# A change to a kernel

A Trainium2 kernel in Tile. Each change is traced through the code before it is run; then its result is given, and at the end why.

## The inputs

From the reference program:

~~~python
D_MODEL = 1024
BATCH = 1
SEQ = 1024
DEPTH = 1
DEC_BATCH = 8
DEC_SEQ = 1
PAST_LEN = 8192
PAGE_SIZE = 128
S5_WIDTH = D_MODEL // 2
S5_GROUP = 16
S5_GROUPS = S5_WIDTH // S5_GROUP
S5_STATE = 64
DT_MIN = 1e-3
DT_MAX = 1e-1
RWKV_HEAD = 64
RWKV_WIDTH = D_MODEL // 2
RWKV_HEADS = RWKV_WIDTH // RWKV_HEAD
W_LORA = 64
A_LORA = 64
G_LORA = 128
N_SHIFT = 3 * RWKV_WIDTH + W_LORA + A_LORA + G_LORA
RWKV_SPLITS = (RWKV_WIDTH, 2 * RWKV_WIDTH, 3 * RWKV_WIDTH, 3 * RWKV_WIDTH + W_LORA, 3 * RWKV_WIDTH + W_LORA + A_LORA)
N_IN = S5_WIDTH + N_SHIFT + 2 * D_MODEL
D_FF = 128 * ((8 * D_MODEL // 3 + 127) // 128)
N_MOD = 9
NORM_EPS = 1e-6
GN_EPS = 64e-5
kernel_name = 'hybrid_s5_rwkv7_macaron_adaln_step'
_first_inputs = setup_inputs
_narrow_inputs = setup_inputs
~~~

The reference program's inputs, by name, type and shape:

~~~text
x_prompt: float32 [1, 1024, 1024]
x_sample: float32 [8, 1, 1024]
c_prompt: float32 [1, 1024]
c_sample: float32 [8, 1024]
state_s5_re: float32 [8, 32, 64]
state_s5_im: float32 [8, 32, 64]
state_wkv: float32 [8, 8, 64, 64]
state_shift: float32 [8, 1792]
w_ada: float32 [1024, 9216]
b_ada: float32 [9216]
g_ffn1: float32 [1024]
g_mix: float32 [1024]
g_ffn2: float32 [1024]
g_final: float32 [1024]
ffn1_w1: float32 [1024, 2816]
ffn1_w3: float32 [1024, 2816]
ffn1_w2: float32 [2816, 1024]
ffn2_w1: float32 [1024, 2816]
ffn2_w3: float32 [1024, 2816]
ffn2_w2: float32 [2816, 1024]
w_in: float32 [1024, 4352]
mu_shift: float32 [1792]
s5_lam_re: float32 [32, 64]
s5_lam_im: float32 [32, 64]
s5_log_dt: float32 [32]
s5_b_re: float32 [32, 64, 16]
s5_b_im: float32 [32, 64, 16]
s5_c_re: float32 [32, 16, 64]
s5_c_im: float32 [32, 16, 64]
s5_d: float32 [512]
s5_glu_v: float32 [512, 1024]
s5_glu_g: float32 [512, 1024]
rwkv_w0: float32 [512]
rwkv_w2: float32 [64, 512]
rwkv_a0: float32 [512]
rwkv_a2: float32 [64, 512]
rwkv_g2: float32 [128, 512]
rwkv_k_k: float32 [512]
rwkv_k_a: float32 [512]
rwkv_r_k: float32 [8, 64]
rwkv_ln_w: float32 [512]
rwkv_ln_b: float32 [512]
rwkv_proj: float32 [512, 1024]
w_out: float32 [1024, 1024]
~~~

## The kernel

This version passes the check below. Parts that the changes do not touch are left out, as marked.

~~~python
import math
from contextlib import ExitStack
import numpy as np
import concourse.bacc as bacc
import concourse.bass as bass
import concourse.tile as tile
from concourse import mybir
from concourse.bass_utils import run_bass_kernel_spmd
F32 = mybir.dt.float32
F32R = mybir.dt.float32r
I32 = mybir.dt.int32
U32 = mybir.dt.uint32
AF = mybir.ActivationFunctionType
ALU = mybir.AluOpType
AX = mybir.AxisListType
PSUM = bass.MemoryType.PSUM
DRAM = bass.MemoryType.DRAM
P = 128
D = 1024
KD = D // P
NP = 1024
NB = 8
T = NP + NB
CH = T // 3
LP = NP - 2 * CH
FF = 2816
NF = FF // P
NORM_EPS = 1e-6
GN_EPS = 64e-5
HS = (slice(0, 64), slice(64, 128))
CF = (("ident", P), ("ones", P), ("bones", P), ("su", 64), ("ui", 64), ("up", P), ("i64", 64))
CF_W = sum(w for _, w in CF)
def host_consts():
# ... lines 34 to 43 left out
        "ui": r % 64 <= c64,
        "up": np.concatenate([up(4), up(5)], axis=1),
        "i64": m == c64,
    }
    cf = np.concatenate([d[n].astype(np.float32) for n, _ in CF], axis=1)
    return np.ascontiguousarray(cf)
def cs(c):
    return slice(c * CH, (c + 1) * CH)
class Net:
    def __init__(self, tc, ins, outs, ctx):
        self.tc = tc
        self.nc = tc.nc
        self.i = ins
        self.o = outs
        self.io = {**ins, **outs}
        self.ctx = ctx
        self.n = 0
        self.gates = {}
    def nm(self, s):
        self.n += 1
        return f"{s}_{self.n}"
    def pool(self, ctx, name, bufs=1, space=None, side=None):
        kw = dict(name=name, bufs=bufs)
        if space is not None:
            kw["space"] = space
        if space is not DRAM:
            kw["reuse_waits"] = "tile"
        if side is not None:
            kw["side"] = side
        return ctx.enter_context(self.tc.tile_pool(**kw))
    def t(self, pool, shape, tag, dt=F32, bufs=None):
        kw = {} if bufs is None else {"bufs": bufs}
        return pool.tile(list(shape), dt, name=self.nm(tag), tag=tag, **kw)
    def consts(self):
        nc = self.nc
        self.cp = self.pool(self.ctx, "const")
        cp = self.cp
        cf = self.t(cp, [P, CF_W], "cf")
        nc.scalar.dma_start(cf, self.i["k_cf"])
        o = 0
# ... lines 84 to 89 left out
        self.ones, self.ident = self.k["ones"], self.k["ident"]
        eps = self.t(cp, [P, 3], "eps")
        nc.vector.memset(eps[:, 2:3], 0.0)
        nc.vector.memset(eps[:, 0:1], NORM_EPS)
        nc.vector.memset(eps[:, 1:2], GN_EPS)
        self.eps = eps
    def split(self, hi, lo, src):
        nc = self.nc
        nc.scalar.copy(hi, src)
        nc.vector.tensor_sub(lo, src, hi.bitcast(F32))
    def wload(self, *srcs, pool=None):
        nc = self.nc
        wp, (nr, nw) = pool or self.wp
        shape = [P] + list(srcs[0].shape[1:])
        n = shape[1]
        if len(srcs) > 1:
            shape[1] *= len(srcs)
        raw = self.t(wp, shape, "wr", bufs=nr)
        hi = self.t(wp, shape, "wh", F32R, bufs=nw)
        lo = self.t(wp, shape, "wl", F32R, bufs=nw)
        for q, src in enumerate(srcs):
            nc.sync.dma_start(raw if len(srcs) == 1 else raw[:, q * n:(q + 1) * n], src)
        self.split(hi, lo, raw)
        return hi, lo
    def wcols(self, w, j, n=P):
        return self.wload(w[:, j * n:(j + 1) * n].rearrange("(k p) f -> p k f", p=P))
    def dense(self, terms, c, tag="mm", cols=None):
        nc = self.nc
        cols = cs(c) if cols is None else cols
        n = cols.stop - cols.start
        pt = self.t(self.pp, [P, n], tag)
        last = len(terms) - 1
        for q, (wh, wl, xh, xl) in enumerate(terms):
            nc.tensor.matmul(pt, wh, xh[:, cols], start=q == 0, stop=False)
            nc.tensor.matmul(pt, wh, xl[:, cols], start=False, stop=False)
            nc.tensor.matmul(pt, wl, xh[:, cols], start=False, stop=q == last)
        return pt
    def tr(self, out, in_):
        k = in_.shape[0]
        self.nc.tensor.transpose(out, in_, self.ident[:k, :k])
    def ada_init(self, sp):
        nc, cp = self.nc, self.cp
        c9 = self.t(sp, [9, D], "c9")
        nc.scalar.dma_start(c9[0:1, :], self.i["c_prompt"])
        nc.scalar.dma_start(c9[1:9, :], self.i["c_sample"])
        nc.scalar.activation(c9, c9, AF.Silu)
        ba = self.t(sp, [72, P], "ba")
        nc.scalar.dma_start(ba, self.i["b_ada"].rearrange("(m p) -> m p", p=P))
        gn = self.t(sp, [32, P], "gn")
        for q, g in enumerate(("g_ffn1", "g_mix", "g_ffn2", "g_final")):
            nc.scalar.dma_start(gn[8 * q:8 * q + 8, :], self.i[g].rearrange("(m p) -> m p", p=P))
        cT = self.t(cp, [P, KD, 32], "cT")
        nc.vector.memset(cT, 0.0)
        pt = self.t(self.pp, [P, KD, 9], "mm")
        for k in range(KD):
            self.tr(pt[:, k, :], c9[:, k * P:(k + 1) * P])
        nc.vector.tensor_copy(cT[:, :, 0:9], pt)
        self.cT = cT
        pt = self.t(self.pp, [P, 104], "mm")
        self.tr(pt[:, 0:72], ba)
        self.tr(pt[:, 72:104], gn)
        vb = self.t(cp, [P, 104], "vb")
        nc.vector.tensor_copy(vb, pt)
        self.bada = vb[:, 0:72]
        self.gn = vb[:, 72:104]
        self.mod = self.t(cp, [P, 72, 9], "mod")
    def ada_steps(self, strips, pool):
        nc = self.nc
        w = self.i["w_ada"]
        ng = len(strips)
        pt = self.t(self.pp, [P, 512], "ada")
        for k in range(KD):
            for g, c0 in enumerate(strips):
                wt = self.t(pool, [P, 512], "wada")
                nc.sync.dma_start(wt, w[k * P:(k + 1) * P, c0:c0 + 512])
                nc.tensor.matmul(pt[32 * g:32 * g + 32, :], self.cT[:, k, :], wt, start=k == 0, stop=k == KD - 1)
            if k < KD - 1:
                yield
        m = 32 * ng
        row = self.t(pool, [P, 512], "adarow", bufs=1)
        nc.vector.tensor_copy(row[:m], pt[:m])
        pq = self.t(self.pp, [P, 4, P], "ada")
        for q in range(4):
            self.tr(pq[:, q, :m], row[:m, q * P:(q + 1) * P])
        for g, c0 in enumerate(strips):
            m0 = c0 // P
            nc.vector.tensor_add(
                self.mod[:, m0:m0 + 4, :], pq[:, :, 32 * g:32 * g + 9],
                self.bada[:, m0:m0 + 4].unsqueeze(2).to_broadcast([P, 4, 9]))
        yield
    def norm_params(self, q, a, ks):
        nc = self.nc
        n = ks.stop - ks.start
        sc = self.mod[:, 24 * q + 8 + ks.start:24 * q + 8 + ks.stop, :]
        nc.vector.scalar_tensor_tensor(
            a[:, ks, :], sc, 1.0, self.gn[:, 8 * q + ks.start:8 * q + ks.stop].unsqueeze(2).to_broadcast([P, n, 9]),
            op0=ALU.add, op1=ALU.mult)
    def gate_params(self, q, mul):
        nc = self.nc
        if q not in self.gates:
            g = self.gates[q] = self.t(self.cp, [P, 8, 9], f"modG{q}")
            nc.vector.tensor_scalar(g, self.mod[:, 24 * q + 16:24 * q + 24, :], mul, None, op0=ALU.mult)
        return self.gates[q]
    def rsqrt(self, pt, scale, eps_col, pool, floor=None, n=CH, m=P, tmp=None):
        nc = self.nc
        sfx = "" if n == CH else str(n)
        v = self.t(pool, [P, n], "rs_v" + sfx, bufs=1 if tmp is None else 2)[:m]
        y, a = (self.t(pool, [P, n], tmp or tag + sfx, bufs=1 if tmp is None else 3)[:m] for tag in ("rs_y", "rs_a"))
        if floor is None:
            e = self.eps[:m, eps_col:eps_col + 1]
            nc.vector.tensor_scalar(v, pt, scale, e, op0=ALU.mult, op1=ALU.add)
        else:
            nc.vector.tensor_scalar(v, pt, floor, None, op0=ALU.max)
        nc.scalar.activation(y, v, AF.Abs_reciprocal_sqrt)
        nc.vector.tensor_mul(a, y, y)
        nc.vector.scalar_tensor_tensor(a, a, -0.5, v, op0=ALU.mult, op1=ALU.mult)
        nc.vector.scalar_tensor_tensor(v, a, 1.5, y, op0=ALU.add, op1=ALU.mult)
        return v
    def rstd_chunk(self, h, c, pool, tag="mm"):
        nc = self.nc
        acc = [None, None]
        for k in range(KD):
            sq = self.t(pool, [P, CH], "ss_sq" if k > 1 else f"ss_{k}", bufs=3 if k > 1 else 1)
            nc.scalar.activation(sq, h[k][:, cs(c)], AF.Square)
            if k < 2:
                acc[k] = sq
            else:
                nc.gpsimd.tensor_add(acc[k % 2], acc[k % 2], sq)
        pt = self.t(self.pp, [P, CH], tag)
        for z in range(2):
            nc.tensor.matmul(pt, self.ones, acc[z], start=z == 0, stop=z == 1)
        return self.rsqrt(pt, 1.0 / D, 0, pool, tmp="ss_sq")
    def norm_apply(self, h, q, c, rs, xh, xl, pool, a):
        nc, v = self.nc, self.nc.vector
        sh = self.mod[:, 24 * q:24 * q + 8, :]
        n = LP if c == 2 else CH
        for k in range(KD):
            t = self.t(pool, [P, CH], "nm_t", bufs=3)
            x = h[k][:, cs(c)]
            hi, lo = xh[k][:, cs(c)], xl[k][:, cs(c)]
            if k % 2:
                nc.gpsimd.tensor_mul(t[:, :n], x[:, :n], rs[:, :n])
                nc.scalar.activation(hi[:, :n], t[:, :n], AF.Identity, scale=a[:, k, 0:1], bias=sh[:, k, 0:1])
                v.tensor_scalar(t[:, :n], t[:, :n], a[:, k, 0:1], sh[:, k, 0:1], op0=ALU.mult, op1=ALU.add)
                v.tensor_sub(lo[:, :n], t[:, :n], hi[:, :n].bitcast(F32))
            else:
                v.scalar_tensor_tensor(t[:, :n], x[:, :n], a[:, k, 0:1], rs[:, :n], op0=ALU.mult, op1=ALU.mult)
                nc.scalar.activation(hi[:, :n], t[:, :n], AF.Identity, bias=sh[:, k, 0:1])
                v.scalar_tensor_tensor(lo[:, :n], t[:, :n], sh[:, k, 0:1], hi[:, :n].bitcast(F32),
                                       op0=ALU.add, op1=ALU.subtract)
            if c == 2:
                nc.gpsimd.tensor_mul(t[:, n:], x[:, n:], rs[:, n:])
                nc.gpsimd.tensor_mul(t[:, n:], t[:, n:], a[:, k, 1:9])
                nc.gpsimd.tensor_add(t[:, n:], t[:, n:], sh[:, k, 1:9])
                self.split(hi[:, n:], lo[:, n:], t[:, n:])
    def norm_steps(self, h, q, pool):
        a = self.t(self.cp, [P, 8, 9], f"modA{q}")
        self.norm_params(q, a, slice(0, 8))
        rs = {}
        def scale(c, tag):
            rs[c] = self.rstd_chunk(h, c, pool, tag)
        return scale, lambda c, xh, xl: self.norm_apply(h, q, c, rs.pop(c), xh, xl, pool, a)
    def resid(self, h, hin, pt, g, d, c):
        nc = self.nc
        np_ = LP if c == 2 else CH
        c0 = c * CH
        nc.vector.scalar_tensor_tensor(
            h[d][:, c0:c0 + np_], pt[:, :np_], g[:, d, 0:1], hin[d][:, c0:c0 + np_],
            op0=ALU.mult, op1=ALU.add)
        if c == 2:
            tm = self.t(self.cp, [P, NB], "resid_s", bufs=4)
            nc.vector.tensor_mul(tm, pt[:, LP:], g[:, d, 1:9])
            nc.vector.tensor_add(h[d][:, NP:], tm, hin[d][:, NP:])
    def ffn(self, h, q, w1, w3, w2, xh, xl, gp, groups, hooks=None, wp2=None, wide=None):
        nc = self.nc
        def hidden(a1, a3, gh, gl, c):
            p1 = self.dense([(a1[0][:, k], a1[1][:, k], xh[k], xl[k]) for k in range(KD)], c)
            p3 = self.dense([(a3[0][:, k], a3[1][:, k], xh[k], xl[k]) for k in range(KD)], c)
            s = self.t(gp, [P, CH], "silu", bufs=2)
            nc.scalar.activation(s, p1, AF.Silu)
            nc.vector.tensor_mul(s, s, p3)
            self.split(gh[:, cs(c)], gl[:, cs(c)], s)
            if hooks is not None:
                next(hooks, None)
        def out(b, gt, c):
            g = self.gate_params(q, 0.5)
            for d in range(KD):
                ds_ = slice(d * P, (d + 1) * P)
                p2 = self.dense([(b[e][0][:, ds_], b[e][1][:, ds_], *gt[e]) for e in range(len(gt))], c)
                self.resid(h, h, p2, g, d, c)
        tiles = lambda: [self.t(gp, [P, T], tg, F32R, bufs=3) for tg in ("gh", "gl")]
        load2 = lambda fs: [self.wload(w2[f * P:(f + 1) * P, :], pool=wp2) for f in fs]
        for fs in groups:
            gt = []
            if wide is None or "H" in wide:
                for f in fs:
                    a1, a3 = self.wcols(w1, f), self.wcols(w3, f)
                    gt.append(tiles())
                    for c in range(3):
                        hidden(a1, a3, *gt[-1], c)
            else:
                aw = [(self.wcols(w1, f), self.wcols(w3, f)) for f in fs]
                gt = [tiles() for _ in fs]
            b = None
            for step in wide or ("O0", "O1", "O2"):
                if callable(step):
                    step()
                elif step[0] == "O":
                    b = b or load2(fs)
                    out(b, gt, int(step[1]))
                elif step != "H":
                    for a, g in zip(aw, gt):
                        hidden(*a, *g, int(step[1]))
    def load_x(self, h, g, pool):
        nc = self.nc
        xt = []
        n = 3 if g < 2 else 2
        for j in range(n):
            x = self.t(pool, [P, D], "xin", bufs=3)
            r0 = (3 * g + j) * P
            nc.sync.dma_start(x, self.i["x_prompt"][0, r0:r0 + P, :])
            xt.append(x)
        m = n * P
        if g == 2:
            xs = self.t(pool, [NB, D], "xin", bufs=3)
            nc.sync.dma_start(xs, self.i["x_sample"].rearrange("b s d -> (b s) d"))
            xt.append(xs)
            m += NB
        for k in range(KD):
            pt = self.t(self.pp, [P, 3 * P], "mm")
            for j, x in enumerate(xt):
                self.tr(pt[:, j * P:j * P + x.shape[0]], x[:, k * P:(k + 1) * P])
            dst = h[k][:, 3 * g * P:3 * g * P + m]
            if k % 2:
                nc.vector.tensor_copy(dst, pt[:, :m])
            else:
                nc.scalar.copy(dst, pt[:, :m])
    def final_out(self, h, tiles, pool, gf):
        nc, v = self.nc, self.nc.vector
        for tt in tiles:
            n = NB if tt == 8 else P
            tok = slice(tt * P, tt * P + n)
            ps = self.t(self.pp, [P, 1], "sm")[:n]
            for k in range(KD):
                sq = self.t(pool, [P, P], "f_sq", bufs=4)[:, :n]
                nc.scalar.activation(sq, h[k][:, tok], AF.Square)
                nc.tensor.matmul(ps, sq, self.ones[:, 0:1], start=k == 0, stop=k == KD - 1)
            y = self.t(pool, [P, D], "yout", bufs=2)[:n]
            pts = []
            for half in range(2):
                pt = self.t(self.pp, [P, 4, P], "mm")[:n]
                for j in range(4):
                    self.tr(pt[:, j, :], h[half * 4 + j][:, tok])
                pts.append(pt.rearrange("p j t -> p (j t)"))
            rs = self.rsqrt(ps, 1.0 / D, 0, pool, n=1, m=n)
            for half in range(2):
                fs = slice(512 * half, 512 * half + 512)
                v.scalar_tensor_tensor(y[:, fs], pts[half], rs, gf[:n, fs], op0=ALU.mult, op1=ALU.mult)
            dst = self.o["y_sample"].rearrange("b s d -> (b s) d") if tt == 8 else self.o["y_prompt"][0, tok, :]
            nc.sync.dma_start(dst, y)
    def exp_small(self, out, x, pool, n):
# ... lines 351 to 390 left out
    def cmul(self, ore, oim, are, aim, bre, bim, t1, eng=None):
        e = eng or self.nc.vector
        e.tensor_mul(ore, are, bre)
        e.tensor_mul(t1, aim, bim)
        e.tensor_sub(ore, ore, t1)
        e.tensor_mul(oim, are, bim)
        e.tensor_mul(t1, aim, bre)
        e.tensor_add(oim, oim, t1)
    def s5_prep(self, sp):
        nc, cp, i = self.nc, self.cp, self.i
        v = nc.vector
        self.sBp = self.t(self.dp, [P, 16, 2, P], "s5_bp")
        self.sCP = self.t(self.dp, [P, 16, 2, 9, 16], "s5_cp")
        self.sTab = self.t(self.dp, [P, 16, 2, P], "s5_tab")
        self.sK = self.t(self.dp, [16, 32, 240], "s5_k")
        lb = self.t(cp, [P, 2, 16], "s5_lb")
        mag8 = self.t(cp, [P, 16], "s5_mag8")
        self.s5_lb, self.s5_mag8 = lb, mag8
        raw = self.t(sp, [16, 3, P], "raw")
        nc.sync.dma_start(raw[:, 0, :], i["s5_lam_re"].rearrange("(gp g2) n -> gp (g2 n)", g2=2))
        nc.sync.dma_start(raw[:, 1, :], i["s5_lam_im"].rearrange("(gp g2) n -> gp (g2 n)", g2=2))
        ld = self.t(sp, [16, 2], "ld")
        nc.sync.dma_start(ld, i["s5_log_dt"].rearrange("(gp g2) -> gp g2", g2=2))
        v.tensor_copy(raw[:, 2, :].rearrange("p (g n) -> p g n", g=2), ld.unsqueeze(2).to_broadcast([16, 2, 64]))
        pt = self.t(self.pp, [P, 3, 16], "ada")
        for q in range(3):
            self.tr(pt[:, q, :], raw[:, q, :])
# ... lines 418 to 465 left out
        bsrc = self.t(sp, [P, 2, 16, 16], "bsrc")
        for z, nm in enumerate(("s5_b_re", "s5_b_im")):
            nc.sync.dma_start(bsrc[:, z], i[nm].rearrange("(gp g2) n c -> (g2 n) gp c", g2=2))
        bb = self.t(sp, [P, 2, 16, 16], "bb")
        tb = self.t(sp, [P, 16, 16], "tb")
        bc = lambda a: a.unsqueeze(2).to_broadcast([P, 16, 16])
        self.cmul(bb[:, 0], bb[:, 1], bc(kre), bc(kim), bsrc[:, 0], bsrc[:, 1], tb)
        cT = self.t(sp, [P, 2, 16, 16], "cTs")
        for z, nm in enumerate(("s5_c_re", "s5_c_im")):
            src = i[nm].rearrange("g c n -> (g c) n")
            for qd in range(4):
                craw = self.t(sp, [P, 64], "craw", bufs=2)
                nc.sync.dma_start(craw, src[qd * P:(qd + 1) * P, :])
                pc = self.t(self.pp, [P, 4, 16], "ada")
                for g2 in range(2):
                    sel = self.ident.rearrange("p (gp g2 c) -> p g2 gp c", g2=2, c=16)[:, g2]
                    nc.tensor.matmul(pc[64 * g2:64 * g2 + 64], craw, sel, start=True, stop=True)
                v.tensor_copy(cT[:, z, qd * 4:qd * 4 + 4, :], pc)
        zer = self.t(sp, [16, 2, 112], "zer")
        v.memset(zer, 0.0)
        yield
        for g in range(16):
# ... lines 488 to 493 left out
            bo = self.t(sp, [P, 2, P], "bo")
            pc = self.t(self.pp, [P, 2, P], "ada")
            for z in range(2):
                self.tr(pc[:, z, :], bp[:, z].rearrange("p s c -> p (s c)"))
# ... lines 498 to 507 left out
            for g2 in range(2):
                pk = self.t(self.pp, [16, P], "ada")
                rows = slice(64 * g2, 64 * g2 + 64)
                for z in range(2):
                    nc.tensor.matmul(pk, bb[rows, z, g, :],
# ... lines 513 to 527 left out
    def s5_quarter(self, qd, X, Xs, us, Z, h0, zs, dbc, pool, tag):
# ... lines 529 to 550 left out
        S = self.t(pool, [P, 4, 2, 144], "q_S")
        for gp in range(4):
# ... lines 553 to 558 left out
        R = self.t(pool, [P, 4, 2, P], "q_R")
# ... lines 560 to 568 left out
        for gp in range(4):
# ... lines 570 to 572 left out
        H = self.t(pool, [P, 4, 2, P + 1], "q_H")
# ... lines 574 to 618 left out
    def s5_mix(self, X, usT, zout, pool, tag="mm"):
# ... lines 620 to 625 left out
        for z, nm in enumerate(("state_s5_re", "state_s5_im")):
# ... lines 627 to 646 left out
        Z = self.t(pool, [P, 8, 512], "s5_Z", bufs=1)
# ... lines 648 to 672 left out
        for q, nm in enumerate(("rwkv_w0", "rwkv_a0", "rwkv_k_k", "rwkv_k_a", "rwkv_ln_w", "rwkv_ln_b")):
# ... lines 674 to 695 left out
    def rw_lora(self, wad, gd):
        nc = self.nc
        nc.scalar.activation(wad[0:64, :], wad[0:64, :], AF.Tanh)
        nc.scalar.activation(gd, gd, AF.Sigmoid)
        self.wad, self.sgd = wad, gd
    @staticmethod
    def inv_half(x, h):
        return x.rearrange("(j h r) -> j h r", j=4, h=2)[:, h, 0:4096].rearrange("j (p c) -> p j c", c=64)
    @staticmethod
    def inv_diag(x):
        return x.rearrange("(q r) -> q r", r=1040)[:, 0:1024].rearrange("q (t s) -> q t s", s=64)[:, :, 0:16]
# ... lines 707 to 709 left out
        nc.scalar.activation(sw, sw, AF.Tanh, scale=0.5 * math.exp(-0.5))
# ... lines 711 to 740 left out
        def scan(dst):
            def f(e, r):
                v.memset(dst[:, :, 0:1], 1.0)
                v.tensor_mul(dst[:, :, 1:65], c3(e), c3(r))
                for c in range(4):
                    v.tensor_tensor_scan(dst[:, c, 1:65], dst[:, c, 1:65], zero, 1.0, op0=ALU.mult, op1=ALU.add)
            return f
        self.rw_decay(sw, new("pt"), new("pr"), ((-1.0, scan(Dp)), (1.0, scan(inv))))
        sq = new("pt")
        nc.scalar.activation(sq, kf, AF.Square, scale=col("kk"))
# ... lines 751 to 759 left out
    def rw_solve(self, n, q, pool):
        nc, v, gp = self.nc, self.nc.vector, self.nc.gpsimd
# ... lines 762 to 767 left out
        R = self.t(pool, [P, 4, 2, 64], "R", bufs=2)
        W = self.t(pool, [P, 4, 2, 2, 64], "W", bufs=3)
# ... lines 770 to 781 left out
        rs = self.t(pool, [P, 4, 64], "rs", bufs=3)
# ... lines 783 to 813 left out
        X, Y = (self.t(pool, [P, 4, 64], tag, bufs=2) for tag in ("Xs", "Ys"))
# ... lines 815 to 823 left out
    def rw_quad(self, n, q, sv, pool):
# ... lines 825 to 839 left out
        WS = self.t(pool, [P, 4, P], "WS", bufs=2)
# ... lines 841 to 844 left out
        SUV = self.t(pool, [P, 4, 2, 2, 64], "SUV", bufs=2)
# ... lines 846 to 853 left out
        X, Y = sv["X"], sv["Y"]
        i64 = self.k["i64"].unsqueeze(1).to_broadcast([P, 4, 64])
        def prod(l, r, to=HS):
            pt = self.t(self.pp, [P, 4, 64], "qd")
            for j in range(4):
                for hs, t in zip(HS, to):
                    nc.tensor.matmul(pt[t, j], l[hs, j], r[hs, j], start=True, stop=True)
            return pt
        for z in range(2):
            Pm = self.t(pool, [P, 4, 64], "Pm")
            v.tensor_add(Pm, prod(sv["Au"][z], X), i64)
            if z == 0:
                X2 = self.t(pool, [P, 4, 64], "X2")
                nc.scalar.copy(X2, prod(Y, Pm))
                X = X2
            Y2 = self.t(pool, [P, 4, 64], f"Y{z}", bufs=1 + z)
            nc.scalar.copy(Y2, prod(Pm, Y, opp if z else HS))
            Y = Y2
# ... lines 872 to 874 left out
        py = [self.t(self.pp, [P, 2, 64], f"y{h}") for h in range(2)]
        pc = self.t(self.pp, [P, 8, 64], "ch")
        mm = nc.tensor.matmul
        SUV, W, WS, Y, rs = (m[x] for x in ("SUV", "W", "WS", "Y", "rs"))
# ... lines 879 to 903 left out
        s1 = self.t(pool, [P, 2, 2], "t_s1")
# ... lines 905 to 930 left out
        def quad(n):
            mq[n] = self.rw_quad(n, q.pop(n), sv.pop(n), pool)
            if n % 4 == 0:
                for h, hs in enumerate(HS):
                    v.memset(mq[n]["SUV"][hs, 0, h, 0], 0.0)
# ... lines 936 to 962 left out
    def rw_sample(self, pool, tag="mm"):
        nc, v = self.nc, self.nc.vector
        smp = slice(NP, T)
        sm = self.t(pool, [P, 12, NB, 4], "sm", bufs=1)
# ... lines 967 to 971 left out
        st = lambda nm: self.io[nm].rearrange("b h i j -> (b h) (i j)")
        S = []
# ... lines 974 to 990 left out
        v.tensor_add(b, perm(pt[:, 1]), bc("a0"))
# ... lines 992 to 1018 left out
        for ib in range(2):
            si = S[ib]
            i16 = slice(16 * ib, 16 * ib + 16)
            row = lambda q: vec[:, q].unsqueeze(1).to_broadcast([P, 16, 64])
            col = lambda x: x.unsqueeze(2).to_broadcast([P, 16, 64])
# ... lines 1024 to 1032 left out
            for ih, hs in enumerate(HS):
                c0 = 2048 * ih + 1024 * ib
                nc.sync.dma_start(st("wkv_sample")[:, c0:c0 + 1024], si[hs].rearrange("p i j -> p (i j)"))
            v.tensor_mul(x, si, row(4))
            v.reduce_sum(yr[:, i16], x, axis=AX.X)
# ... lines 1038 to 1047 left out
        pt = ps([P, NB, 4])
        nc.tensor.matmul(fl(pt), self.k["bones"], fl(tmp), start=True, stop=True)
        v.tensor_mul(bon, pt, vv)
        pt = ps([P, NB, 4])
        nc.tensor.matmul(fl(pt), self.k["bones"], fl(y), start=True, stop=True)
        v.scalar_tensor_tensor(y, pt, -1.0 / 64, y, op0=ALU.mult, op1=ALU.add)
        v.tensor_mul(tmp, y, y)
        pt = ps([P, 32])
        nc.tensor.matmul(pt, self.k["bones"], fl(tmp), start=True, stop=True)
        v.tensor_mul(fl(y), fl(y), self.rsqrt(pt, 1.0 / 64, 1, pool, n=32))
        v.tensor_mul(y, y, bc("lnw"))
# ... lines 1059 to 1061 left out
        for p in range(4):
            nc.tensor.matmul(pt[:, p], self.g2w[:, p * P:(p + 1) * P], self.sgd[:, smp], start=True, stop=True)
        yt = self.t(pool, [P, 4, NB], "smt", bufs=1)
        v.tensor_mul(yt, perm(y), pt)
        for p in range(4):
            nc.sync.dma_start(self.sO[p][:, smp], yt[:, p])
    def mix_init(self, pool, sp):
        nc, v, i = self.nc, self.nc.vector, self.i
        mu = self.t(pool, [P, 14], "mu")
        shT = self.t(pool, [P, 14, NB], "shT")
        last = self.t(pool, [P, 14, 9], "last")
        self.mu, self.shT, self.last = mu, shT, last
        self.edge = self.t(pool, [P, 14], "edge")
        rows = self.t(sp, [14, P], "mu_rows")
        nc.scalar.dma_start(rows, i["mu_shift"].rearrange("(j c) -> j c", c=P))
        sh = self.t(sp, [NB * 14, P], "sh_rows")
        nc.scalar.dma_start(sh, i["state_shift"].rearrange("b (j c) -> (b j) c", c=P))
        pt = self.t(self.pp, [P, (NB + 1) * 14], "ada")
        self.tr(pt[:, 0:14 * NB], sh)
        self.tr(pt[:, 14 * NB:], rows)
        v.tensor_copy(mu, pt[:, 14 * NB:])
        v.tensor_copy(shT, pt[:, 0:14 * NB].rearrange("p (b j) -> p j b", j=14))
    def rwkv_tiles(self, js, xh, xl, pool, dst=None, after=None):
        nc, v = self.nc, self.nc.vector
        ws = [self.wcols(self.i["w_in"], 4 + j) for j in js]
        for c in range(3):
            for j, w in zip(js, ws):
                pt = self.dense([(w[0][:, k], w[1][:, k], xh[k], xl[k]) for k in range(KD)], c)
                cur = self.t(pool, [P, CH + 1], "gate")
                if c == 0:
                    v.memset(cur[:, 0:1], 0.0)
                else:
                    v.tensor_copy(cur[:, 0:1], self.edge[:, j:j + 1])
                nc.scalar.copy(cur[:, 1:], pt)
                if c < 2:
                    v.tensor_copy(self.edge[:, j:j + 1], cur[:, CH:])
                to = (dst or {}).get(j)
                d = self.t(pool, [P, CH + 1], "gate")[:, 0:CH] if to is None else to[:, cs(c)]
                n = LP if c == 2 else CH
                v.tensor_sub(d[:, 0:n], cur[:, 0:n], cur[:, 1:n + 1])
                if c == 2:
                    v.tensor_sub(d[:, LP:], self.shT[:, j, :], cur[:, LP + 1:])
                    v.tensor_copy(self.last[:, j, :], cur[:, LP:])
                v.scalar_tensor_tensor(d, d, self.mu[:, j:j + 1], cur[:, 1:], op0=ALU.mult, op1=ALU.add)
                if to is None:
                    nc.sync.dma_start(self.sMix[j][:, cs(c)], d)
            if after is not None:
                after(c)
    def shift_out(self, pool):
        nc = self.nc
        for j in range(0, 14, 2):
            so = self.t(pool, [P, CH + 1], "gate")[0:9, 0:256]
            pt = self.t(self.pp, [9, 2, P], "mm")
            for q in range(2):
                self.tr(pt[:, q, :], self.last[:, j + q, :])
            nc.scalar.copy(so.rearrange("b (j c) -> b j c", c=P), pt)
            nc.sync.dma_start(self.o["shift_prompt"][:, j * P:(j + 2) * P], so[0:1])
            nc.sync.dma_start(self.o["shift_sample"][:, j * P:(j + 2) * P], so[1:9])
    def s5_in(self, xh, xl, X, usT, pool):
# ... lines 1121 to 1126 left out
        def proj(cols):
            pt = self.t(self.pp, [P, 512], "mm")
            for k in range(KD):
                a, b = xh[k][:, cols], xl[k][:, cols]
                nc.tensor.matmul(pt, a, ws[k][0], start=k == 0, stop=False)
                nc.tensor.matmul(pt, a, ws[k][1], start=False, stop=False)
                nc.tensor.matmul(pt, b, ws[k][0], start=False, stop=k == KD - 1)
            return pt
        for s in range(8):
            pt = proj(slice(s, NP, 8))
            nc.scalar.copy(X[:, :, s, :], pt.rearrange("p (g c) -> p g c", c=16))
        pt = proj(slice(T - P, T))
        us = self.t(pool, [P, 512], "s5_us", bufs=1)
        v.tensor_copy(us, pt)
        pq = self.t(self.pp, [P, 4, P], "mm")
        for ct in range(4):
            self.tr(pq[:, ct, :], us[:, ct * P:(ct + 1) * P])
        v.tensor_copy(usT, pq[:, :, P - NB:])
    def gate_tile(self, j, xh, xl, pool):
        nc = self.nc
        w = self.wcols(self.i["w_in"], 18 + j)
        for c in range(3):
            pt = self.dense([(w[0][:, k], w[1][:, k], xh[k], xl[k]) for k in range(KD)], c)
            g = self.t(pool, [P, CH + 1], "gate")[:, 0:CH]
            nc.scalar.activation(g, pt, AF.Sigmoid)
            nc.sync.dma_start(self.sGate[j][:, cs(c)], g)
    def glu_tile(self, d, z, pool):
        nc, v = self.nc, self.nc.vector
        col = lambda nm: self.i[nm][:, d * P:(d + 1) * P].rearrange("(k p) f -> p k f", p=P)
        hi, lo = self.wload(col("s5_glu_v"), col("s5_glu_g"))
        for c in range(3):
# ... lines 1158 to 1166 left out
    def merge(self, h, o, mtile, pool, wp2, after):
        nc, v = self.nc, self.nc.vector
        g = self.gate_params(1, 1.0)
        for grp in range(4):
            ms = []
            ds2 = (2 * grp, 2 * grp + 1)
            for d in ds2:
                hi, lo = self.wload(self.i["rwkv_proj"][:, d * P:(d + 1) * P].rearrange("(k p) f -> p k f", p=P))
                mh, ml = mtile(d), mtile(d)
                for c in range(3):
# ... lines 1177 to 1181 left out
                    v.tensor_add(gb, gb, m5)
                    self.split(mh[:, cs(c)], ml[:, cs(c)], gb)
                ms.append((mh, ml))
            b = [self.wload(self.i["w_out"][d * P:(d + 1) * P, :], pool=wp2) for d in ds2]
            for c in range(3):
                for d in range(KD):
                    ds_ = slice(d * P, (d + 1) * P)
                    p2 = self.dense([(b[e][0][:, ds_], b[e][1][:, ds_], *ms[e]) for e in range(2)], c)
                    self.resid(h, h, p2, g, d, c)
                if grp == 3:
                    after(c)
class PsumTags:
    def __init__(self, net, ctx, name, bufs):
        self.pool = net.pool(ctx, name, 1, PSUM)
        self.bufs = bufs
    def tile(self, shape, dt, name=None, tag=None):
        return self.pool.tile(shape, dt, name=name, tag=tag, bufs=self.bufs[tag])
def hybrid_step(tc, ins, outs):
    with ExitStack() as ctx:
        N = Net(tc, ins, outs, ctx)
        nc = tc.nc
        N.consts()
        N.dp = N.pool(ctx, "scratch", 1, DRAM)
        N.sMix = [N.t(N.dp, [P, T], f"sMix{j}") for j in range(12)]
        N.sGate = [N.t(N.dp, [P, T], f"sGate{j}") for j in range(16)]
        N.sMs = [N.t(N.dp, [P, T], f"sMs{j}") for j in range(8)]
        N.sInv = [[N.t(N.dp, [32 * 1040], f"sInv{j}{z}") for z in range(3)] for j in range(2)]
        N.sS = N.t(N.dp, [64, 384], "sS")
        sH = [N.t(N.dp, [P, T], f"sH{k}") for k in range(KD)]
        sZ = [N.t(N.dp, [P, T], f"sZ{k}") for k in range(4)]
        sO = N.sO = [N.t(N.dp, [P, T], f"sO{k}") for k in range(4)]
        xp = N.pool(ctx, "x")
        def xtiles(side):
            return [N.t(xp, [P, T], f"x{side}", F32R, bufs=8) for _ in range(8)]
        s1, bg, nm = ExitStack(), ExitStack(), ExitStack()
        N.wp = N.pool(s1, "w1"), (2, 3)
        N.pp = PsumTags(N, s1, "pp1", {"mm": 6, "ada": 2})
        hp = N.pool(s1, "h1")
        h = [N.t(hp, [P, T], f"h{k}") for k in range(KD)]
        ml = N.pool(ctx, "mixv", side="right")
        adap = N.pool(bg, "ada", 6, side="right")
        s5p = N.pool(bg, "s5p", side="right")
        xh, xl = xtiles("a"), xtiles("b")
        with ExitStack() as st:
            lp = N.pool(st, "ld", 1)
            N.ada_init(lp)
            N.load_x(h, 0, lp)
            a0 = N.t(N.cp, [P, 8, 9], "modA0")
            for hf in range(2):
                for _ in N.ada_steps([hf * 512, 1024 + hf * 512], adap):
                    pass
                N.norm_params(0, a0, slice(4 * hf, 4 * hf + 4))
                if hf == 0:
                    N.load_x(h, 1, lp)
            N.load_x(h, 2, lp)
            np_ = N.pool(nm, "nm1", side="right")
            for c in range(3):
                N.norm_apply(h, 0, c, N.rstd_chunk(h, c, np_), xh, xl, np_, a0)
        nm.close()
        def background():
            for q, _ in enumerate(N.ada_steps([2048, 2560], adap)):
                if q % 2:
                    yield
            for r in range(3):
                yield from N.ada_steps([3072 + 2048 * r + 512 * q for q in range(4)], adap)
            N.mix_init(ml, s5p)
            yield from N.s5_prep(s5p)
        hooks = background()
        w123 = lambda n: [ins[f"ffn{n}_w{j}"] for j in (1, 3, 2)]
        groups = [(f, f + 1) for f in range(0, NF, 2)]
        gp = N.pool(s1, "g1")
        N.ffn(h, 0, *w123(1), xh, xl, gp, groups[:-1], hooks)
        for _ in hooks:
            pass
        bg.close()
        s2 = ExitStack()
        mp = N.pool(s2, "mix", 4, side="right")
        w2 = N.pool(s2, "w2", side="right"), (1, 2)
        scale, apply = N.norm_steps(h, 1, N.pool(s1, "nm2"))
        N.ffn(h, 0, *w123(1), xh, xl, gp, groups[-1:], wide=(
            "H", "O0", "O1", lambda: scale(0, "ada"), "O2", lambda: apply(0, xh, xl), lambda: scale(1, "ada")))
        N.mix_src = lambda p, w, tok: N.sMix[w * 4 + p][:, tok]
        N.wp = w2
        def late(c):
            if c == 0:
                apply(1, xh, xl)
                scale(2, "ada")
            elif c == 1:
                apply(2, xh, xl)
                for k in range(KD):
                    nc.sync.dma_start(sH[k], h[k])
        N.rwkv_tiles((4, 0), xh, xl, mp, after=late)
        s1.close()
        wl = N.pool(s2, "lora", side="right")
        wad = N.t(wl, [P, T], "wad")
        gd = N.t(wl, [P, T], "gd")
        with ExitStack() as st:
            N.pp = PsumTags(N, st, "pp2", {"mm": 4, "s5": 4})
            with ExitStack() as s5:
                sp = N.pool(s5, "s5")
                X = N.t(sp, [P, 32, 8, 16], "s5_X")
                usT = N.t(sp, [P, 4, NB], "s5_usT")
                with ExitStack() as s5w:
                    N.wp = N.pool(s5w, "w5"), (2, 5)
                    N.rwkv_tiles((12, 13), xh, xl, mp, {12: wad, 13: gd})
# ... lines 1287 to 1290 left out
            for q in (8, 5, 1, 9, 6, 2, 10):
                N.rwkv_tiles((q,), xh, xl, mp)
        sp = ExitStack()
        N.pp = PsumTags(N, sp, "pp3", {"mm": 2, "sv": 1, "qd": 1, "ch": 1, "y0": 1, "y1": 1, "tl": 1})
        with ExitStack() as st:
            rp = N.pool(st, "rw")
            N.rw_init(rp, wl)
            mark = tc.tile_snap_priority()
            for q in (7, 3, 11):
                N.rwkv_tiles((q,), xh, xl, mp)
            with tc.high_priority(offset=tc.tile_snap_priority() - mark + 10000):
                N.rw_run(rp)
        N.shift_out(mp)
        for j in range(16):
            N.gate_tile(j, xh, xl, mp)
        def reload(tiles, src):
            for c in range(3):
                for k in range(4):
                    raw = N.t(mp, [P, CH + 1], "gate")[:, 0:CH]
                    nc.sync.dma_start(raw, src[k][:, cs(c)])
                    N.split(tiles[2 * k][:, cs(c)], tiles[2 * k + 1][:, cs(c)], raw)
            return list(zip(tiles[0::2], tiles[1::2]))
        z = reload(xtiles("a"), sZ)
        for d in range(4):
            N.glu_tile(d, z, mp)
        sp.close()
        N.pp = PsumTags(N, ctx, "pp4", {"mm": 7, "sm": 1})
        with ExitStack() as st:
            N.rw_sample(N.pool(st, "sm", side="right"), "sm")
        for d in range(4, KD):
            N.glu_tile(d, z, mp)
        o = reload(xtiles("b"), sO)
        w3 = N.pool(ctx, "w3"), (1, 2)
        hp = N.pool(ctx, "h3")
        h = [N.t(hp, [P, T], f"h3{k}") for k in range(KD)]
        for k in range(KD):
            nc.sync.dma_start(h[k], sH[k])
        with ExitStack() as nm:
            scale, apply = N.norm_steps(h, 2, N.pool(nm, "nm3"))
            with ExitStack() as st:
                m3 = N.pool(st, "m3", 4)
                mt = lambda d: N.t(xp, [P, T], "xa", F32R, bufs=8) if d < 6 else N.t(m3, [P, T], "m3", F32R)
                N.merge(h, o, mt, mp, w3, lambda c: scale(0, "sm") if c == 1 else None)
            s2.close()
            xh, xl = xtiles("b"), xtiles("a")
            apply(0, xh, xl)
            scale(1, "sm")
            N.wp = N.pool(ctx, "wF2", side="right"), (2, 4)
            N.ffn(h, 2, *w123(2), xh, xl, N.pool(nm, "g20"), groups[:1], wp2=w3, wide=(
                "H0", lambda: apply(1, xh, xl), lambda: scale(2, "sm"), "H1", lambda: apply(2, xh, xl), "H2", "O0", "O1", "O2"))
        gp = N.pool(ctx, "g2")
        N.ffn(h, 2, *w123(2), xh, xl, gp, groups[1:-1], wp2=w3)
        fp = N.pool(ctx, "fin")
        gf = N.t(fp, [P, D], "gf")
        nc.sync.dma_start(gf, ins["g_final"].rearrange("(o c) -> o c", o=1).to_broadcast([P, D]))
        fin = lambda *tiles: lambda: N.final_out(h, tiles, fp, gf)
        N.ffn(h, 2, *w123(2), xh, xl, gp, groups[-1:], wp2=w3, wide=(
            "H0", "H1", "O0", "H2", fin(0, 1), "O1", fin(2, 3, 4), "O2", fin(5, 6, 7, 8)))
_OUTS = (
    ("y_prompt", (1, NP, D)), ("y_sample", (NB, 1, D)),
    ("s5_re_prompt", (1, 32, 64)), ("s5_im_prompt", (1, 32, 64)),
    ("wkv_prompt", (1, 8, 64, 64)), ("shift_prompt", (1, 1792)),
    ("s5_re_sample", (NB, 32, 64)), ("s5_im_sample", (NB, 32, 64)),
    ("wkv_sample", (NB, 8, 64, 64)), ("shift_sample", (NB, 1792)),
)
def kernel(**inputs):
    arrays = {n: np.ascontiguousarray(a) for n, a in inputs.items()}
    arrays["k_cf"] = host_consts()
    nc = bacc.Bacc("TRN2", target_bir_lowering=False, num_devices=1)
    ins = {n: nc.dram_tensor(n, a.shape, mybir.dt.from_np(a.dtype), kind="ExternalInput").ap()
           for n, a in arrays.items()}
    outs = {n: nc.dram_tensor(n, s, F32, kind="ExternalOutput").ap() for n, s in _OUTS}
    with tile.TileContext(nc) as tc:
        hybrid_step(tc, ins, outs)
    res = run_bass_kernel_spmd(nc, [arrays], core_ids=[0])
    r = res.results[0]
    return tuple(np.asarray(r[n]) for n, _ in _OUTS)
~~~

## The check

Each version is built for the chip and then run in the instruction-level simulator with its race detector on. The run must end, and the outputs must be finite and agree with the reference within bounds. A version can fail by a data race, a semaphore race, a deadlock, NaN or inf, wrong values, a read of memory that it has not written, or a refusal by the build. The simulator fills memory that was never written with NaN and refuses most reads of bytes that still belong to an earlier tile. Tile gives a tile its slot at its first write; tiles of one tag take their slots in the order in which the code first writes them, while other ready work may be reordered; a deadlock over slots is found when the kernel is built.

## Change 1, to the kernel above

~~~diff
--- before.py
+++ after.py
@@ -59,6 +59,7 @@
         self.ctx = ctx
         self.n = 0
         self.gates = {}
+        self.a = {}
     def nm(self, s):
         self.n += 1
         return f"{s}_{self.n}"
@@ -129,7 +130,7 @@
         self.nc.tensor.transpose(out, in_, self.ident[:k, :k])
     def ada_init(self, sp):
         nc, cp = self.nc, self.cp
-        c9 = self.t(sp, [9, D], "c9")
+        c9 = self.t(sp, [P, D], "xin", bufs=3)[0:9]
         nc.scalar.dma_start(c9[0:1, :], self.i["c_prompt"])
         nc.scalar.dma_start(c9[1:9, :], self.i["c_sample"])
         nc.scalar.activation(c9, c9, AF.Silu)
@@ -177,8 +178,9 @@
                 self.mod[:, m0:m0 + 4, :], pq[:, :, 32 * g:32 * g + 9],
                 self.bada[:, m0:m0 + 4].unsqueeze(2).to_broadcast([P, 4, 9]))
         yield
-    def norm_params(self, q, a, ks):
-        nc = self.nc
+    def norm_params(self, q, ks):
+        nc = self.nc
+        a = self.a[q]
         n = ks.stop - ks.start
         sc = self.mod[:, 24 * q + 8 + ks.start:24 * q + 8 + ks.stop, :]
         nc.vector.scalar_tensor_tensor(
@@ -219,9 +221,9 @@
         for z in range(2):
             nc.tensor.matmul(pt, self.ones, acc[z], start=z == 0, stop=z == 1)
         return self.rsqrt(pt, 1.0 / D, 0, pool, tmp="ss_sq")
-    def norm_apply(self, h, q, c, rs, xh, xl, pool, a):
+    def norm_apply(self, h, q, c, rs, xh, xl, pool):
         nc, v = self.nc, self.nc.vector
-        sh = self.mod[:, 24 * q:24 * q + 8, :]
+        sh, a = self.mod[:, 24 * q:24 * q + 8, :], self.a[q]
         n = LP if c == 2 else CH
         for k in range(KD):
             t = self.t(pool, [P, CH], "nm_t", bufs=3)
@@ -242,13 +244,14 @@
                 nc.gpsimd.tensor_mul(t[:, n:], t[:, n:], a[:, k, 1:9])
                 nc.gpsimd.tensor_add(t[:, n:], t[:, n:], sh[:, k, 1:9])
                 self.split(hi[:, n:], lo[:, n:], t[:, n:])
-    def norm_steps(self, h, q, pool):
-        a = self.t(self.cp, [P, 8, 9], f"modA{q}")
-        self.norm_params(q, a, slice(0, 8))
+    def norm_steps(self, h, q, pool, params=True):
+        self.a[q] = self.t(self.cp, [P, 8, 9], f"modA{q}")
+        if params:
+            self.norm_params(q, slice(0, 8))
         rs = {}
         def scale(c, tag):
             rs[c] = self.rstd_chunk(h, c, pool, tag)
-        return scale, lambda c, xh, xl: self.norm_apply(h, q, c, rs.pop(c), xh, xl, pool, a)
+        return scale, lambda c, xh, xl: self.norm_apply(h, q, c, rs.pop(c), xh, xl, pool)
     def resid(self, h, hin, pt, g, d, c):
         nc = self.nc
         np_ = LP if c == 2 else CH
@@ -280,26 +283,21 @@
         tiles = lambda: [self.t(gp, [P, T], tg, F32R, bufs=3) for tg in ("gh", "gl")]
         load2 = lambda fs: [self.wload(w2[f * P:(f + 1) * P, :], pool=wp2) for f in fs]
         for fs in groups:
-            gt = []
-            if wide is None or "H" in wide:
-                for f in fs:
-                    a1, a3 = self.wcols(w1, f), self.wcols(w3, f)
-                    gt.append(tiles())
-                    for c in range(3):
-                        hidden(a1, a3, *gt[-1], c)
-            else:
-                aw = [(self.wcols(w1, f), self.wcols(w3, f)) for f in fs]
-                gt = [tiles() for _ in fs]
-            b = None
-            for step in wide or ("O0", "O1", "O2"):
+            aw, gt, b = {}, {}, None
+            for step in wide or ("H.0", "H.1", "O0", "O1", "O2"):
                 if callable(step):
                     step()
                 elif step[0] == "O":
                     b = b or load2(fs)
-                    out(b, gt, int(step[1]))
-                elif step != "H":
-                    for a, g in zip(aw, gt):
-                        hidden(*a, *g, int(step[1]))
+                    out(b, [gt[e] for e in range(len(fs))], int(step[1]))
+                else:
+                    cc, e = step[1:].split(".")
+                    for e in (range(len(fs)) if e == "*" else (int(e),)):
+                        if e not in aw:
+                            aw[e] = self.wcols(w1, fs[e]), self.wcols(w3, fs[e])
+                            gt[e] = tiles()
+                        for c in (range(3) if cc == "" else (int(cc),)):
+                            hidden(*aw[e], *gt[e], c)
     def load_x(self, h, g, pool):
         nc = self.nc
         xt = []
@@ -1220,24 +1218,25 @@
         h = [N.t(hp, [P, T], f"h{k}") for k in range(KD)]
         ml = N.pool(ctx, "mixv", side="right")
         adap = N.pool(bg, "ada", 6, side="right")
-        s5p = N.pool(bg, "s5p", side="right")
         xh, xl = xtiles("a"), xtiles("b")
-        with ExitStack() as st:
-            lp = N.pool(st, "ld", 1)
-            N.ada_init(lp)
-            N.load_x(h, 0, lp)
-            a0 = N.t(N.cp, [P, 8, 9], "modA0")
-            for hf in range(2):
-                for _ in N.ada_steps([hf * 512, 1024 + hf * 512], adap):
-                    pass
-                N.norm_params(0, a0, slice(4 * hf, 4 * hf + 4))
-                if hf == 0:
-                    N.load_x(h, 1, lp)
-            N.load_x(h, 2, lp)
-            np_ = N.pool(nm, "nm1", side="right")
-            for c in range(3):
-                N.norm_apply(h, 0, c, N.rstd_chunk(h, c, np_), xh, xl, np_, a0)
-        nm.close()
+        lp, np_ = N.pool(nm, "ld", 1, side="right"), N.pool(nm, "nm1", side="right")
+        gp = N.pool(s1, "g1")
+        w123 = lambda n: [ins[f"ffn{n}_w{j}"] for j in (1, 3, 2)]
+        groups = [(f, f + 1) for f in range(0, NF, 2)]
+        N.ada_init(lp)
+        N.load_x(h, 0, lp)
+        scale, apply = N.norm_steps(h, 0, np_, params=False)
+        scale(0, "mm")
+        for hf in range(2):
+            for _ in N.ada_steps([hf * 512, 1024 + hf * 512], adap):
+                pass
+            N.norm_params(0, slice(4 * hf, 4 * hf + 4))
+        def chunk(c):
+            def f():
+                N.load_x(h, c, lp)
+                scale(c, "mm")
+                apply(c, xh, xl)
+            return f
         def background():
             for q, _ in enumerate(N.ada_steps([2048, 2560], adap)):
                 if q % 2:
@@ -1247,10 +1246,12 @@
             N.mix_init(ml, s5p)
             yield from N.s5_prep(s5p)
         hooks = background()
-        w123 = lambda n: [ins[f"ffn{n}_w{j}"] for j in (1, 3, 2)]
-        groups = [(f, f + 1) for f in range(0, NF, 2)]
-        gp = N.pool(s1, "g1")
-        N.ffn(h, 0, *w123(1), xh, xl, gp, groups[:-1], hooks)
+        apply(0, xh, xl)
+        N.ffn(h, 0, *w123(1), xh, xl, gp, groups[:1], hooks, wide=(
+            "H0.0", chunk(1), "H1.0", chunk(2), "H2.0", "H.1", "O0", "O1", "O2"))
+        nm.close()
+        s5p = N.pool(bg, "s5p", side="right")
+        N.ffn(h, 0, *w123(1), xh, xl, gp, groups[1:-1], hooks)
         for _ in hooks:
             pass
         bg.close()
@@ -1259,7 +1260,7 @@
         w2 = N.pool(s2, "w2", side="right"), (1, 2)
         scale, apply = N.norm_steps(h, 1, N.pool(s1, "nm2"))
         N.ffn(h, 0, *w123(1), xh, xl, gp, groups[-1:], wide=(
-            "H", "O0", "O1", lambda: scale(0, "ada"), "O2", lambda: apply(0, xh, xl), lambda: scale(1, "ada")))
+            "H.*", "O0", "O1", lambda: scale(0, "ada"), "O2", lambda: apply(0, xh, xl), lambda: scale(1, "ada")))
         N.mix_src = lambda p, w, tok: N.sMix[w * 4 + p][:, tok]
         N.wp = w2
         def late(c):
@@ -1337,7 +1338,8 @@
             scale(1, "sm")
             N.wp = N.pool(ctx, "wF2", side="right"), (2, 4)
             N.ffn(h, 2, *w123(2), xh, xl, N.pool(nm, "g20"), groups[:1], wp2=w3, wide=(
-                "H0", lambda: apply(1, xh, xl), lambda: scale(2, "sm"), "H1", lambda: apply(2, xh, xl), "H2", "O0", "O1", "O2"))
+                "H0.*", lambda: apply(1, xh, xl), lambda: scale(2, "sm"), "H1.*", lambda: apply(2, xh, xl), "H2.*",
+                "O0", "O1", "O2"))
         gp = N.pool(ctx, "g2")
         N.ffn(h, 2, *w123(2), xh, xl, gp, groups[1:-1], wp2=w3)
         fp = N.pool(ctx, "fin")
@@ -1345,7 +1347,7 @@
         nc.sync.dma_start(gf, ins["g_final"].rearrange("(o c) -> o c", o=1).to_broadcast([P, D]))
         fin = lambda *tiles: lambda: N.final_out(h, tiles, fp, gf)
         N.ffn(h, 2, *w123(2), xh, xl, gp, groups[-1:], wp2=w3, wide=(
-            "H0", "H1", "O0", "H2", fin(0, 1), "O1", fin(2, 3, 4), "O2", fin(5, 6, 7, 8)))
+            "H0.*", "H1.*", "O0", "H2.*", fin(0, 1), "O1", fin(2, 3, 4), "O2", fin(5, 6, 7, 8)))
 _OUTS = (
     ("y_prompt", (1, NP, D)), ("y_sample", (NB, 1, D)),
     ("s5_re_prompt", (1, 32, 64)), ("s5_im_prompt", (1, 32, 64)),
~~~

### Trace

1. The diff, hunk by hunk.
   - `Net.__init__` gains `self.a = {}`.
   - `c9` becomes rows 0:9 of a `[P, D]` tile with tag `xin`, 3 slots.
   - `norm_params` and `norm_apply` take the scale tile from `self.a[q]`. `norm_steps` stores `modA{q}` there and may skip the parameters.
   - `ffn` parses steps such as `H0.0`, `H.1` and `H.*`, and keeps `aw` and `gt` as dicts.
   - The start of `hybrid_step` moves `ld` to the right side and opens `g1` early. It computes norm chunks 1 and 2 inside the first ffn group, and opens `s5p` after that group.
   - Three other `wide` tuples are respelled.

2. Does `c9` in `xin` read stale rows or block a slot? The two DMAs write rows 0:1 and 1:9. The Silu works on the same 9 rows, and `tr` reads `c9[:, k * P:(k + 1) * P]` with `ident[:9, :9]`. No row from 9 up is read. First writes under `xin` come in the order c9, x0, x1, x2. With 3 slots, x2 needs the slot of c9, whose last readers are the eight transposes of `ada_init`. Those stand earlier in the code and need only the constants and a `mm` bank, so x2 gets its slot.

3. Who writes `self.a[q]` before its first read? `norm_steps(h, 0, np_, params=False)` creates `modA0` and registers it. The loop then runs `norm_params(0, slice(0, 4))` and `slice(4, 8)`, each after an `ada_steps` call:
   - hf=0 uses strips 0 and 1024, giving mod tiles 0..3 and 8..11.
   - hf=1 uses strips 512 and 1536, giving 4..7 and 12..15.

   `norm_params` reads mod 8..11 and then 12..15. `apply(0, xh, xl)` follows both and reads `a` at all eight k, and mod 0..7. For q=1 and q=2 `params` stays true, as in the old flow. Whether an omitted line also assigns `self.a` cannot be seen, and nothing is assumed about it.

4. Are the columns of `h` present when each chunk is normalised? CH is 1032 // 3 = 344.
   - `load_x` 0 writes 0..383; `scale(0)` reads 0..343.
   - `chunk(1)` loads 384..767, then reads 344..687. Columns 344..383 came from group 0.
   - `chunk(2)` loads 768..1031 (two prompt tiles plus 8 sample columns), then reads 688..1031.

   Every read is covered. Tile orders these accesses itself, being dependencies on the same tiles.

5. Does the hidden layer read unnormalised columns of `xh`? The steps are `"H0.0", chunk(1), "H1.0", chunk(2), "H2.0", "H.1", "O0", "O1", "O2"`. `H0.0` gives cc="0", e="0" and reads columns 0..343 after `apply(0)`. `H1.0` follows `apply(1)`, and `H2.0` follows `apply(2)`. `H.1` gives cc="" and e="1", so chunks 0..2 run for the second tile. All of gt[0] and gt[1] are written before `O0`. `O0` is also the first step that updates `h` through `resid`, and by then every norm read of `h` has been recorded.

6. Can the generator touch `s5p` before it is bound? The first group calls `hidden` six times, so `next(hooks, None)` runs six times. `ada_steps([2048, 2560])` yields 8 times with q=0..7, and only odd q passes on, which uses four calls. The fourth returns after the final `tensor_add`s. Calls five and six stop inside the next `ada_steps`, at k=0 and k=1. `mix_init(ml, s5p)` is therefore reached only in the later groups, after the assignment. `gate_params(0, 0.5)` at `O0` needs mod 16..23, which was finished at call four; six calls precede `O0`.

7. Could the late-bound closures pick up the wrong functions? `chunk` looks up `scale`, `apply`, `xh` and `xl` when called. Both calls occur during the first `N.ffn`, whereas `scale, apply = N.norm_steps(h, 1, ...)` comes only after `groups[1:-1]`. `rs[0]` is set by `scale(0, "mm")` and popped once; entries 1 and 2 are set and popped inside their chunk.

8. Slots in the first group. `w1` has `wh` and `wl` with 3 slots each. aw[0] takes two and holds them through `H2.0`. aw[1] needs two; its second waits for an aw[0] tile whose readers all stand before `H.1`. `load2` takes two more once hidden tiles are released. `gh` and `gl` need 2 of 3. In `np_`, `rs_v` has 2 slots and at most one earlier result is live. The six `sq` tiles and the y, a pair cycle through `ss_sq` in code order, each read by its next instruction or two. No holder waits on a later write, so no cycle forms.

9. PSUM in the first group: `mm` has 6 banks and `ada` 2. An open background accumulation holds one `ada` bank. The chunks use `mm` for `load_x` and `rstd_chunk`, never `ada`, so nothing there competes with the open group.

10. The other step strings. The default `("H.0", "H.1", ...)` runs weights, tiles and three chunks per f, as the removed branch did. `H.*` loops over both f values. `H0.*` now loads tile 1 after the hidden work of tile 0. `wF2` has 4 high and 4 low slots, exactly the four weights live at once. In the last group `O0` comes before `H2.*`, and both gt entries have had chunk 0 written by `H0.*`. `out` receives an ordered list, so `range(len(gt))` and `gt[e]` agree.

11. Pool nesting. On the right the order is `mixv`, `ada`, `ld`, `nm1`. `nm.close()` removes `nm1` and `ld`; `s5p` is then stacked on `ada`, and `bg.close()` removes both. On the left, `w1`, `h1` and `g1` all belong to `s1`. Last-in-first-out holds, and the pools wait on earlier tiles through `reuse_waits`.

12. Space while `ld`, `nm1` and `g1` coexist, in bytes per partition.
    - const as printed, with later tags: cf 2816, eps 32 padded, cT 1024, vb 416, mod 2592, modA 864, modG 864, resid_s 128, lb and mag8 192; sum 8928.
    - x: 16 × 4128 = 66048. w1: 8 × 4096 = 32768. h1: 33024. g1: 6 × 4128 + 2 × 1376 = 27520.
    - mixv: 1088. ada: 7 × 2048 = 14336. ld: 3 × 4096 + 1024 = 13312.
    - nm1: 2 + 3 + 2 + 3 = 10 tiles × 1376 = 13760.

    The total is 210784. The Trainium skill's SBUF page gives about 208 KiB usable, 212992 bytes, leaving 2208. Sharing `xin` saves the 4096 bytes of the old c9, without which this would overflow. Omitted lines could add small tiles to const or mixv, so the margin is thin, though the printed sum fits. After `nm.close()` the set with `s5p` is the same as in the passing version.

13. Weighing. No race, cycle, stale read or unwritten name follows from the printed lines. The riskiest new access is `chunk(2)`'s norm of columns 688..1031 in the middle of the group; it is closed by `N.load_x(h, c, lp)` inside the same function, before `scale` and `apply`. The remaining exposure is the build's space limit, with about 2,000 bytes left on the printed sum. A pass is forecast, with a space refusal as the main alternative.

Verdict before the run: it passes the check (chance of passing: 84 in 100).

### Result

The version passed the check.

## Why change 1 passed

A near version read memory that it had not written, or went out of bounds:

~~~text
RuntimeError: Attempt to read data for sbuf tensor mod_93_204 (id: 37) accessed memory that's uninitialized
~~~

From that version to this one:

~~~diff
--- before.py
+++ after.py
@@ -1238,9 +1238,4 @@
                 apply(c, xh, xl)
             return f
-        apply(0, xh, xl)
-        N.ffn(h, 0, *w123(1), xh, xl, gp, groups[:1], wide=(
-            "H0.0", chunk(1), "H1.0", chunk(2), "H2.0", "H.1", "O0", "O1", "O2"))
-        nm.close()
-        s5p = N.pool(bg, "s5p", side="right")
         def background():
             for q, _ in enumerate(N.ada_steps([2048, 2560], adap)):
@@ -1252,4 +1247,9 @@
             yield from N.s5_prep(s5p)
         hooks = background()
+        apply(0, xh, xl)
+        N.ffn(h, 0, *w123(1), xh, xl, gp, groups[:1], hooks, wide=(
+            "H0.0", chunk(1), "H1.0", chunk(2), "H2.0", "H.1", "O0", "O1", "O2"))
+        nm.close()
+        s5p = N.pool(bg, "s5p", side="right")
         N.ffn(h, 0, *w123(1), xh, xl, gp, groups[1:-1], hooks)
         for _ in hooks:
~~~

`O0` calls `gate_params(0, 0.5)`, which reads `self.mod[:, 24 * q + 16:24 * q + 24, :]`, that is mod 16..23. Only the generator's `N.ada_steps([2048, 2560], adap)` writes these: strip 2048 fills 16..19 and strip 2560 fills 20..23. Each `hidden` call advances it by one `next(hooks, None)`.

In this version the first group receives `hooks`. `ada_steps` yields eight times, seven inside the k loop and once after its `tensor_add`s, and `if q % 2` passes on four of them. Six `hidden` calls precede `O0` (three chunks for each of two tiles), so the fourth has already recorded the writes. Calls five and six reach only the next `ada_steps`, so `s5p`, bound afterwards, is not needed yet.

The near version ran the first group without `hooks` and defined `background` only after it. `O0` then read mod 16..23 with no writer recorded before it. The message names `mod_93_204` as uninitialized; it does not name the reading instruction, which is likely the `tensor_scalar` in `gate_params`. The rule is the checker's, given with the check: memory read must have been written. Which strips had been written comes from the code.

On a chip. No chip run of this version is shown, and a pass in the simulator leaves that open.

The trace in hindsight. The forecast was right. Step 6 decided it: it counted four passed yields, six `hidden` calls before `O0`, and named mod 16..23 as the gate's input, the very tile in the near version's message. Recounted: the printed tiles sum to 210784 bytes, about 2,000 under about 212,800, and the 10 `nm1` tiles take 13760. The run settles the space doubt of step 12, which depended on unseen const and mixv tiles, and the slot question of step 8. Step 11 rested on a guess about `reuse_waits`; the run supports it for this layout only.

To carry over. When a step that reads a table is moved earlier relative to a generator that fills the table, count the generator's advances before that read and check that they reach the writes of exactly the slices read.
